# A change to a kernel

A Trainium2 kernel in Tile. Each change is traced through the code before it is run; then its result is given, and at the end why.

## The inputs

From the reference program:

~~~python
D_MODEL = 1024
BATCH = 1
SEQ = 1024
DEPTH = 1
HEAD_DIM = 64
NSA_HEADS = 8
NSA_KV = 2
NSA_REP = NSA_HEADS // NSA_KV
RWKV_HEADS = 8
NSA_WIDTH = NSA_HEADS * HEAD_DIM
RWKV_WIDTH = RWKV_HEADS * HEAD_DIM
MIX_WIDTH = NSA_WIDTH + RWKV_WIDTH
KV_WIDTH = NSA_KV * HEAD_DIM
ROPE_DIM = HEAD_DIM // 4
ROPE_THETA = 500000.0
CMP_BLOCK = 32
CMP_STRIDE = 16
CMP_HIDDEN = 256
SEL_BLOCK = 64
SEL_TOPK = 8
WINDOW = 512
Q_BLOCK = 128
DECAY_RANK = 64
ICLR_RANK = 64
RWKV_SHIFT_WIDTH = 3 * RWKV_WIDTH + DECAY_RANK + ICLR_RANK
IN_SIZES = (NSA_WIDTH, KV_WIDTH, KV_WIDTH, KV_WIDTH, KV_WIDTH, KV_WIDTH, KV_WIDTH,
            3 * NSA_HEADS, NSA_WIDTH, RWKV_SHIFT_WIDTH, RWKV_WIDTH)
IN_WIDTH = sum(IN_SIZES)
SCALE = HEAD_DIM ** -0.5
RMS_EPS = 1e-6
GN_EPS = 64e-5
NEG_INF = -1e30
FORCE_BONUS = 1e3
kernel_name = "hymba_nsa_rwkv7_hybrid"
_drawn_inputs = setup_inputs
def setup_inputs(seed: int = 0) -> dict:
    key = jax.random.key(seed)
    ks = jax.random.split(key, 24)
    f32 = jnp.float32
    def nrm(k, shape, scale):
        return jax.random.normal(k, shape, f32) * scale
    L = DEPTH
    return {
        "x": nrm(ks[0], (BATCH, SEQ, D_MODEL), 1.0),
        "norm_g": 1.0 + nrm(ks[1], (L, D_MODEL), 0.05),
        "w_in": nrm(ks[2], (L, D_MODEL, IN_WIDTH), D_MODEL ** -0.5),
        "cmp_pos_k": nrm(ks[3], (L, CMP_BLOCK, HEAD_DIM), 0.1),
        "cmp_w1_k": nrm(ks[4], (L, CMP_BLOCK * HEAD_DIM, CMP_HIDDEN), (CMP_BLOCK * HEAD_DIM) ** -0.5),
        "cmp_w2_k": nrm(ks[5], (L, CMP_HIDDEN, HEAD_DIM), CMP_HIDDEN ** -0.5),
        "cmp_pos_v": nrm(ks[6], (L, CMP_BLOCK, HEAD_DIM), 0.1),
        "cmp_w1_v": nrm(ks[7], (L, CMP_BLOCK * HEAD_DIM, CMP_HIDDEN), (CMP_BLOCK * HEAD_DIM) ** -0.5),
        "cmp_w2_v": nrm(ks[8], (L, CMP_HIDDEN, HEAD_DIM), CMP_HIDDEN ** -0.5),
        "shift_mu": jax.random.uniform(ks[9], (L, RWKV_SHIFT_WIDTH), f32),
        "decay_w0": jax.random.uniform(ks[10], (L, RWKV_WIDTH), f32, -4.0, 1.0),
        "decay_up": nrm(ks[11], (L, DECAY_RANK, RWKV_WIDTH), 0.1 * DECAY_RANK ** -0.5),
        "iclr_a0": nrm(ks[12], (L, RWKV_WIDTH), 0.5),
        "iclr_up": nrm(ks[13], (L, ICLR_RANK, RWKV_WIDTH), 0.5 * ICLR_RANK ** -0.5),
        "k_k": 0.85 + nrm(ks[14], (L, RWKV_WIDTH), 0.05),
        "k_a": 1.0 + nrm(ks[15], (L, RWKV_WIDTH), 0.05),
        "r_k": nrm(ks[16], (L, RWKV_WIDTH), 0.1),
        "gn_w": 1.0 + nrm(ks[17], (L, RWKV_WIDTH), 0.05),
        "gn_b": nrm(ks[18], (L, RWKV_WIDTH), 0.02),
        "w_out": nrm(ks[19], (L, MIX_WIDTH, D_MODEL), MIX_WIDTH ** -0.5),
        "final_g": 1.0 + nrm(ks[20], (D_MODEL,), 0.05),
    }
def setup_inputs(seed=0):
    import zlib
    import numpy as np
    out = dict(_drawn_inputs(seed))
    spreads = {}
    factors = {'cmp_pos_k': 8.0,
     'cmp_w1_k': 3.713,
     'cmp_w2_k': 3.753,
     'cmp_pos_v': 6.011,
     'decay_up': 8.0,
     'k_k': 6.378,
     'k_a': 2.952,
     'gn_w': 3.099,
     'gn_b': 7.681}
    for name, (base, spread) in spreads.items():
        noise = np.random.default_rng([zlib.crc32(name.encode()), seed]).standard_normal(out[name].shape)
        drawn = base * np.exp(spread * noise) if base else spread * noise
        out[name] = __import__('jax').numpy.asarray(drawn.astype(out[name].dtype))
    for name, factor in factors.items():
        out[name] = (out[name] * factor).astype(out[name].dtype)
    return out
~~~

## The kernel

This version passes the check below. Parts that the changes do not touch are left out, as marked.

~~~python
import math
from contextlib import ExitStack
import numpy as np
import concourse.bass as bass
import concourse.tile as tile
from concourse import mybir
from concourse.masks import make_identity
FT = mybir.dt.float32
FR = mybir.dt.float32r
BF = mybir.dt.bfloat16
I32 = mybir.dt.int32
AF = mybir.ActivationFunctionType
OP = mybir.AluOpType
AX = mybir.AxisListType
PSUM = bass.MemoryType.PSUM
DRAM = bass.MemoryType.DRAM
S = 1024
D = 1024
NEG = -1e30
C_Q, C_KC, C_VC, C_KS, C_VS, C_KW, C_VW, C_GL, C_GN, C_R = (
    0, 512, 640, 768, 896, 1024, 1152, 1280, 1304, 1816)
C_K, C_V, C_WD, C_GR = 2328, 2840, 3352, 3480
DECAY = math.exp(-0.5)
def shape_constants():
# ... lines 25 to 34 left out
    pair = np.tile(pair, (2, 1)).astype(f32)
# ... lines 36 to 61 left out
M_PAIR, M_ONES, M_CEN, M_LANE, M_END = 0, 128, 256, 384, 640
L_CM, L_IMP, L_END = 512, 1024, 1097
def trunk_kernel(ctx, tc, x, norm_g, w_in, cmp_pos_k, cmp_w1_k, cmp_w2_k, cmp_pos_v, cmp_w1_v,
# ... lines 65 to 67 left out
    V, A, G, T = nc.vector, nc.scalar, nc.gpsimd, nc.tensor
    def plain(a):
        return a.bitcast(FT) if a.dtype == FR else a
    def dma(o, i):
        return nc.sync.dma_start(plain(o), plain(i))
    def show(name, ap):
        if dbg and name in dbg:
            dma(dbg[name], ap)
    def pool(stack, name, side=None, space=None, bufs=1):
        kw = dict(name=name, bufs=bufs, reuse_waits="tile")
        if side:
            kw["side"] = side
        if space:
            kw["space"] = space
        return stack.enter_context(tc.tile_pool(**kw))
    const = ctx.enter_context(tc.tile_pool(name="const", bufs=1, side="left"))
    small = ctx.enter_context(tc.tile_pool(name="small", bufs=2, side="left"))
    dram = ctx.enter_context(tc.tile_pool(name="dram", bufs=1, space=DRAM))
    proj_stack, start_stack, rwkv_stack, elem_stack = (ExitStack() for _ in range(4))
    pj = pool(proj_stack, "pj", "left")
    jps = pool(proj_stack, "jps", "left", PSUM)
    def psJ(name="pj"):
        return jps.tile([128, 512], FT, tag="J", name=name, bufs=2)
    def st(dt=FT, name="st"):
        return pj.tile([128, 512], dt, tag="st", name=name, bufs=4)
    def mm(o, l, r, start=True, stop=True):
        return T.matmul(o, l, r, start=start, stop=stop)
    ident = const.tile([128, 128], FT, name="ident")
    make_identity(nc, ident)
    id2 = const.tile([128, 64], FT, name="id2")
    for e in range(2):
        G.tensor_copy(id2[e * 64:e * 64 + 64, :], ident[e * 64:e * 64 + 64, e * 64:e * 64 + 64])
    mi = pj.tile([128, M_LANE - M_ONES], FT, name="mi")
    ones2 = mi[:, 0:128]
    center = mi[:, 128:256]
    pair01 = pj.tile([128, 128], BF, name="pair01")
    rst = pj.tile([128, 512], BF, name="rst")
    G.memset(rst, 1.0)
    G.memset(rst.rearrange("p (c t) -> p c t", t=64)[:, :, 0:1], 0.0)
    cols = const.tile([128, 80], FT, name="cols")
    NP = 73
# ... lines 109 to 122 left out
    dv = const.tile([128, 13 + 4 * 4], FT, name="dv")
    def prepare_constants(prow):
        p = psJ("pcol")
        T.transpose(p[:, :NP], prow[:NP, :], ident[:NP, :NP])
        V.tensor_copy(cols[:, :NP], p[:, :NP])
        V.tensor_scalar(dv[:, 0:13], cols[:, 0:13], -1.0, 1.0, op0=OP.mult, op1=OP.add)
        V.tensor_scalar(dv[:, 13:21], cols[:, 13:21], 0.5, None, op0=OP.mult)
        V.tensor_scalar(dv[:, 21:25], cols[:, 25:29], -0.5, 1.0, op0=OP.mult, op1=OP.add)
        V.tensor_scalar(dv[:, 25:29], cols[:, 25:29], 0.5, None, op0=OP.mult)
    def mu(i):
        return cols[:, i:i + 1]
    def omm(i):
        return dv[:, i:i + 1]
    def hw0(f):
        return dv[:, 13 + f:14 + f]
    def ha0(f):
        return dv[:, 17 + f:18 + f]
    def kkc(f):
        return cols[:, 21 + f:22 + f]
    def ka1(f):
        return dv[:, 21 + f:22 + f]
    def ka2(f):
        return dv[:, 25 + f:26 + f]
    def rkc(f):
        return cols[:, 29 + f:30 + f]
    def gnw(f):
        return cols[:, 33 + f:34 + f]
    def gnb(f):
        return cols[:, 37 + f:38 + f]
    def rsqrt(pool, v, n, tag, wide=None):
        ii = pool.tile([128, n], I32, tag=tag + "i", name=tag + "i")
        y = pool.tile([128, n], FT, tag=tag + "y", name=tag + "y")
        a = pool.tile([128, n], FT, tag=tag + "a", name=tag + "a")
        V.tensor_scalar(ii, v.bitcast(I32), 1, None, op0=OP.arith_shift_right)
        if n == 1:
            hv = pool.tile([128, 1], FT, tag=tag + "h", name=tag + "h")
            V.tensor_scalar(hv, v, -0.5, None, op0=OP.mult)
        V.tensor_scalar(y.bitcast(I32), ii, -1.0, float(0x5F3759DF), op0=OP.mult, op1=OP.add)
        for i in range(3):
            if n == 1:
                V.scalar_tensor_tensor(a, y, hv, y, op0=OP.mult, op1=OP.mult)
            else:
                V.tensor_tensor(a, v, y, op=OP.mult)
                V.scalar_tensor_tensor(a, a, -0.5, y, op0=OP.mult, op1=OP.mult)
            if wide is None or i < 2:
                V.scalar_tensor_tensor(y, a, 1.5, y, op0=OP.add, op1=OP.mult)
            else:
                V.scalar_tensor_tensor(wide, a.unsqueeze(2).to_broadcast([128, n, 64]), 1.5,
                                       y.unsqueeze(2).to_broadcast([128, n, 64]),
                                       op0=OP.add, op1=OP.mult)
        return y
    dQ = dram.tile([512, S], FT, name="dQ")
    dU = dram.tile([128, 3, 512], FR, name="dU")
    dG = dram.tile([2, 40, S], FR, name="dG")
    dQH = dram.tile([512, S], FR, name="dQH")
    dQL = dram.tile([512, S], FR, name="dQL")
    dKHa, dKLa = dram.tile([256, S], FR, name="dKHa"), dram.tile([256, S], FR, name="dKLa")
    dKFa = dram.tile([256, S], FT, name="dKFa")
    dKH, dKL, dKF = ([t[b * 128:b * 128 + 128, :] for b in range(2)] for t in (dKHa, dKLa, dKFa))
    dKC = [dram.tile([128, S], FT, name=f"dKC{b}") for b in range(2)]
    dV = dram.tile([2, S, 128], FT, name="dV")
    dSG = dram.tile([4, 128, S], FT, name="dSG")
    dS = [dram.tile([128, 512], FT, name=f"dS{n}") for n in range(8)]
    dY = dram.tile([4, 128, S], FT, name="dY")
    dM = [dram.tile([4, 128, S], FT, name=f"dM{i}") for i in range(3)]
    dSR = dram.tile([4, 128, S], FT, name="dSR")
    hh = [pj.tile([128, 8, 512], FR, name=f"hh{i}") for i in range(2)]
    hl = [pj.tile([128, 8, 512], FR, name=f"hl{i}") for i in range(2)]
    wv = w_in.rearrange("l (k p) c -> p (l k) c", p=128)
    gt = const.tile([128, 8, 24], FT, name="gt")
    def start_stage():
        sp = pool(start_stack, "start", "right")
        sps = pool(start_stack, "startps", "right", PSUM)
        gb = sp.tile([128, D], FT, name="gb")
        xr = x.rearrange("b (n p) d -> (b n) p d", p=128)
        xts = [sp.tile([128, D], FT, name=f"x{t}") for t in range(8)]
        for c in (slice(0, 512), slice(512, D)):
            dma(xts[0][:, c], xr[0][:, c])
        dma(gb, norm_g.to_broadcast([128, D]))
        wh, wl = [], []
        raws = []
        for q in range(4):
            dma(xts[q + 1], xr[q + 1])
            raw = sp.tile([128, 2, 280], FT, name=f"vr{q}")
            for src, n, dst in ((C_VS, 128, 0), (C_VW, 152, 128)):
                dma(raw[:, :, dst:dst + n], wv[:, 2 * q:2 * q + 2, src:src + n])
            raws.append(raw)
        for t in range(5, 8):
            dma(xts[t], xr[t])
        prow = sp.tile([80, 128], FT, name="prow")
        ups = [sp.tile([128, 512], FT, name=f"up{i}") for i in range(2)]
        pair = sp.tile([128, 128], FT, name="pair")
        load_constants(prow, ups, pair)
        for raw in raws:
            h_ = sp.tile([128, 2, 280], FR, tag="vh", name="vh", bufs=4)
            l_ = sp.tile([128, 2, 280], FR, tag="vl", name="vl", bufs=4)
            A.activation(h_, raw, AF.Copy)
            G.tensor_tensor(l_, raw, h_.bitcast(FT), op=OP.subtract)
            for j in range(2):
                wh.append(h_[:, j, :])
                wl.append(l_[:, j, :])
        for t in range(8):
            xt = xts[t]
            h = sp.tile([128, D], FT, tag="h", name="h", bufs=3)
            ss = small.tile([128, 2], FT, tag="ss", name="ss", bufs=3)
            vv = small.tile([128, 1], FT, tag="vv", name="vv", bufs=3)
            parts = (slice(0, 512), slice(512, D)) if t == 0 else (slice(0, D),)
            for j, c in enumerate(parts):
                A.activation(h[:, c], xt[:, c], AF.Square, accum_out=ss[:, j:j + 1])
            V.tensor_scalar(vv, ss[:, 0:1], 1.0 / D, 1e-6, op0=OP.mult, op1=OP.add)
            if t == 0:
                V.scalar_tensor_tensor(vv, ss[:, 1:2], 1.0 / D, vv, op0=OP.mult, op1=OP.add)
            rs = rsqrt(small, vv, 1, "rs")
            for c in parts:
                V.scalar_tensor_tensor(h[:, c], xt[:, c], rs, gb[:, c], op0=OP.mult, op1=OP.mult)
            half, o = t // 4, slice((t % 4) * 128, (t % 4) * 128 + 128)
            p = sps.tile([128, 1024], FT, tag="ht", name="ht", bufs=2)
            for k in range(8):
                T.transpose(p[:, k * 128:(k + 1) * 128], h[:, k * 128:(k + 1) * 128], ident)
            pv = p.rearrange("p (k t) -> p k t", t=128)
            A.activation(hh[half][:, :, o], pv, AF.Copy)
            V.tensor_tensor(hl[half][:, :, o], pv, hh[half][:, :, o].bitcast(FT), op=OP.subtract)
        for t in range(8):
            half, o = t // 4, slice((t % 4) * 128, (t % 4) * 128 + 128)
            if t == 5:
                prepare_constants(prow)
                G.tensor_copy(pair01, pair)
            p = psJ("pv")
            for k in range(8):
                a, b = hh[half][:, k, o], hl[half][:, k, o]
                mm(p[:, :280], a, wh[k], start=(k == 0), stop=False)
                mm(p[:, :280], b, wh[k], start=False, stop=False)
                mm(p[:, :280], a, wl[k], start=False, stop=(k == 7))
            vs_ = st()
            A.activation(vs_[:, 0:256], p[:, 0:256], AF.Copy)
            dma(dV[:, t * 128:t * 128 + 128, :].rearrange("b t c -> t b c"),
                vs_[:, 0:256].rearrange("p (b c) -> p b c", b=2))
            A.activation(gt[:, t, :], p[:, 256:280], AF.Tanh, scale=0.5)
        V.tensor_scalar(gt, gt, 0.5, 0.5, op0=OP.mult, op1=OP.add)
        up = sp.tile([128, 3, 512], FR, name="up")
        for i in range(2):
            A.activation(up[:, i, :], ups[i], AF.Copy)
            r = slice(i * 64, i * 64 + 64)
            G.tensor_tensor(up[r, 2, :], ups[i][r], up[r, i, :].bitcast(FT), op=OP.subtract)
        dma(dU, up)
        ar_ = sp.tile([40, 2, S], FT, name="augr")
        dma(ar_, aug.rearrange("b p t -> p b t"))
        ag = sp.tile([40, 2, S], FR, name="aug")
        A.activation(ag, ar_, AF.Copy)
        dma(dG.rearrange("b p t -> p b t"), ag)
    def behind(later, earlier):
        if earlier is not None:
            tc.add_manual_dep(later.ins, earlier.ins.name,
                              mybir.DependencyInfo(mybir.DependencyClass.Sync,
                                                   mybir.DependencyReason.DATA), reason="buffer")
        return later
    class Group:
        def __init__(self, name, pieces, use):
            self.name, self.pieces, self.use, self.w = name, pieces, use, []
        def fetch(self, q, after=None):
            ks = slice(4 * q, 4 * q + 4)
            self.raw = pj.tile([128, 4, 128], FT, tag="wr", name=self.name + "r", bufs=1)
            for src, n, dst in self.pieces:
                behind(dma(self.raw[:, :, dst:dst + n], wv[:, ks, src:src + n]), after)
        def split(self, after=None):
            wh = pj.tile([128, 4, 128], FR, tag="wh", name=self.name + "h", bufs=3)
            wl = pj.tile([128, 4, 128], FR, tag="wl", name=self.name + "l", bufs=3)
            behind(A.activation(wh, self.raw, AF.Copy), after)
            self.w.append((wh, wl))
            return behind(V.tensor_tensor(wl, self.raw, wh.bitcast(FT), op=OP.subtract), after)
        def run(self):
            for half in range(2):
                p = psJ("p_" + self.name)
                for k in range(8):
                    wh, wl = (t[:, k % 4, :] for t in self.w[k // 4])
                    a, b = hh[half][:, k, :], hl[half][:, k, :]
                    yield mm(p, wh, a, start=(k == 0), stop=False)
                    yield mm(p, wl, a, start=False, stop=False)
                    ins = mm(p, wh, b, start=False, stop=(k == 7))
                    if k == 7:
                        self.use(p, half)
                    yield ins
    class Filler:
        def __init__(self, groups):
            self.groups, self.at, self.gen, self.i, self.cut = groups, -1, None, 0, None
        def weights(self, ins):
            if self.at + 1 == len(self.groups):
                return
            g = self.groups[self.at + 1]
            if self.i == 2:
                g.fetch(0, self.cut)
            elif self.i == 22:
                g.fetch(1, g.split(ins))
            elif self.i == 40:
                self.cut = g.split(ins)
        def step(self, n):
            while n and self.at < len(self.groups):
                if self.gen is None:
                    self.at += 1
                    if self.at == len(self.groups):
                        return
                    if self.at == 0:
                        for q in range(2):
                            self.groups[0].fetch(q)
                            self.cut = self.groups[0].split()
                    self.gen, self.i = self.groups[self.at].run(), 0
                try:
                    self.weights(next(self.gen))
                    self.i += 1
                    n -= 1
                except StopIteration:
                    self.gen = None
        def through(self, name):
            last = [g.name for g in self.groups].index(name)
            while self.at < last or (self.at == last and self.gen is not None):
                self.step(1)
    def shifted(i, outs):
        last = []
        def use(p, half):
            mt = pj.tile([128, 513], FT, tag="mt", name="mt", bufs=1)
            if half == 0:
                G.memset(mt[:, 0:1], 0.0)
            else:
                G.tensor_copy(mt[:, 0:1], last[0])
            A.activation(mt[:, 1:513], p, AF.Copy, scale=mu(i))
            if half == 0:
                last.append(small.tile([128, 1], FT, tag="last", name="last"))
                G.tensor_copy(last[0], mt[:, 512:513])
            V.scalar_tensor_tensor(outs[half], p, omm(i), mt[:, 0:512], op0=OP.mult, op1=OP.add)
        return use
    wS = pj.tile([128, S], FR, name="wS")
    aS = pj.tile([128, S], FR, name="aS")
    up_f = {}
    state = [None]
    HP = [slice(0, 64), slice(64, 128)]
    OP_ = [slice(64, 128), slice(0, 64)]
    def r2(name, bufs, shape=(128, 512), dt=FT):
        return rw.tile(list(shape), dt, tag=name, name=name, bufs=bufs)
    def e2(name, bufs, shape=(128, 512)):
        return re.tile(list(shape), FT, tag=name, name=name, bufs=bufs)
    def s2t():
        return e2("s2", 5)
    def psb1(tag, bufs=1):
        return lambda name: rps.tile([128, 512], FT, tag=tag, name=name, bufs=bufs)
    psE, psB, psN, psC, psY = psb1("E"), psb1("B", 2), psb1("N"), psb1("C"), psb1("Y")
    def v3(t, n=64):
        return t.rearrange("p (c t) -> p c t", t=n)
    FI = (slice(0, 256), slice(256, 512))
    def wkv_load(n, which=(0, 1, 2)):
        fp, qd = n // 4, n % 4
        ts_ = slice(qd * 256, qd * 256 + 256)
        rkv = U.setdefault(n, dict(rkv=[None] * 3))["rkv"]
        for i in which:
            rkv[i] = e2("mix" + "rkv"[i], 2)
            dma(rkv[i].rearrange("p (f t) -> p f t", f=2),
                dM[i].rearrange("f p t -> p f t")[:, 2 * fp:2 * fp + 2, ts_])
        if qd == 0 and 0 in which:
            up_f[fp] = rw.tile([128, 3, 256], FR, tag="up", name="up", bufs=1)
            dma(up_f[fp], dU[:, :, fp * 256:fp * 256 + 256])
    def wkv_elementwise(n):
        fp, qd = n // 4, n % 4
        r, k, _ = U[n]["rkv"]
        hs = slice(qd * 256, qd * 256 + 256)
        up = up_f[fp]
        sq = s2t()
        for fi in range(2):
            A.activation(sq[:, FI[fi]], k[:, FI[fi]], AF.Square, scale=kkc(2 * fp + fi))
        p = psE("pss")
        for c in range(4):
            mm(p[:, 2 * c:2 * c + 2], sq[:, c * 128:(c + 1) * 128], mi[:, 0:128:64])
        ss = small.tile([128, 8], FT, tag="kss", name="kss")
        V.tensor_scalar(ss, p[:, :8], 1e-24, None, op0=OP.max)
        yield
        rn = s2t()
        rsqrt(small, ss, 8, "krs", v3(rn))
        yield
        p = psE("pw")
        for fi in range(2):
            fs = slice(fi * 128, fi * 128 + 128)
            mm(p[:, FI[fi]], up[:, 0, fs], wS[:, hs], stop=False)
            mm(p[:, FI[fi]], up[0:64, 2, fs], wS[0:64, hs], start=False)
        cum = s2t()
        for fi in range(2):
            A.activation(cum[:, FI[fi]], p[:, FI[fi]], AF.Tanh, bias=hw0(2 * fp + fi), scale=0.5)
        V.tensor_scalar(cum, cum, -0.5 * DECAY, -0.5 * DECAY, op0=OP.mult, op1=OP.add)
        V.tensor_tensor_scan(cum, rst, cum, 0.0, op0=OP.mult, op1=OP.add)
        yield
        P = s2t()
        A.activation(P, cum, AF.Exp)
        iP = s2t()
        A.activation(iP, cum, AF.Exp, scale=-1.0)
        p = psE("pa_")
        for fi in range(2):
            fs = slice(fi * 128, fi * 128 + 128)
            mm(p[:, FI[fi]], up[:, 1, fs], aS[:, hs], stop=False)
            mm(p[:, FI[fi]], up[64:128, 2, fs], aS[64:128, hs], start=False)
        th = s2t()
        for fi in range(2):
            A.activation(th[:, FI[fi]], p[:, FI[fi]], AF.Tanh, bias=ha0(2 * fp + fi), scale=0.5)
# ... lines 422 to 447 left out
        PC = small.tile([128, 8], FT, tag="PC", name="PC", bufs=4)
# ... lines 449 to 461 left out
    def wkv_products(n):
# ... lines 463 to 466 left out
        dA = dram.tile([2, 2, 8, 32, 32], FT, tag="dA", name="dA", bufs=2)
        dT = dram.tile([2, 2, 8, 32, 32], FT, tag="dT", name="dT", bufs=2)
# ... lines 469 to 569 left out
    def wkv_chain(n):
# ... lines 571 to 573 left out
        py = psY("py")
        pairs = [(fi, e) for fi in range(2) for e in range(2)]
        for c in range(4):
            pc = psC("pc")
            pv = pc[:, 0:384].rearrange("p (f w) -> p f w", w=192)
            z = small.tile([128, 2, 64], FT, tag="z", name="z", bufs=1)
# ... lines 580 to 608 left out
            if c == 3:
                if n < 7:
                    sq, y = r2("nq", 1), r2("ny", 1)
                else:
                    sq = st(name="nsq")
                    y = pj.tile([128, 513], FT, tag="mt", name="ny7", bufs=1)[:, 0:512]
# ... lines 615 to 619 left out
    def wkv_norm(n):
# ... lines 621 to 626 left out
        vv = small.tile([128, 8], FT, tag="yss", name="yss")
# ... lines 628 to 647 left out
        yield
    def silu2(dst):
        def use(p, half):
            o = st(name="silu")
            A.activation(o, p, AF.Tanh, scale=0.5)
            V.scalar_tensor_tensor(o, o, 1.0, p, op0=OP.add, op1=OP.mult)
            dma(dst[:, half * 512:half * 512 + 512], o)
        return use
    def split_out(scale, dfull, dh, dl, rows0):
        def use(p, half):
            hs = slice(half * 512, half * 512 + 512)
            a, ah, al = st(FT, "spa"), st(FR, "sph"), st(FR, "spl")
            A.activation(a, p, AF.Copy, scale=scale)
            A.activation(ah, a, AF.Copy)
            V.tensor_tensor(al, a, ah.bitcast(FT), op=OP.subtract)
            dma(dfull[rows0:rows0 + 128, hs], a)
            dma(dh[rows0:rows0 + 128, hs], ah)
            dma(dl[rows0:rows0 + 128, hs], al)
        return use
    def rotate():
        ct, sn = c4([128, S], FT, "ropc"), c4([128, S], FT, "rops")
        sets = []
        for src, dh, dl in ((dQ, dQH, dQL), (dKFa, dKHa, dKLa)):
            v = src.rearrange("(h d) t -> h d t", d=64)
            n = v.shape[0] * 8
            a, w = c4([128, S], FT, "ropa"), c4([128, S], FT, "ropw")
# ... lines 674 to 676 left out
            for hf in range(2):
                rows = slice(hf * 64, hf * 64 + n)
                dma(a[rows], v[:, hf * 8:hf * 8 + 8, :])
                dma(w[rows], v[:, 8 - hf * 8:16 - hf * 8, :])
            sets.append((slice(0, 64 + n), n, a, w, dh, dl))
        for i, tb in enumerate((ct, sn)):
            for hf in range(2):
# ... lines 684 to 700 left out
    def compress(b, w1, w2):
        kc = []
        for g in range(2):
            k2 = c4([128, S], FT, "kc2")
            dma(k2[0:64, :], dKC[b][g * 64:g * 64 + 64, :])
            dma(k2[64:128, 0:1023], dKC[b][g * 64:g * 64 + 64, 1:1024])
            kc.append(k2.rearrange("p (b s) -> p s b", s=16))
        w1v = w1.rearrange("l (u p) c -> p (l u) c", p=128)
        w2t = cp.tile([128, 2, 64], FT, tag="w2", name="w2", bufs=1)
        dma(w2t, w2.rearrange("l (n p) d -> p (l n) d", p=128))
        s2 = cp.tile([128, 2, 126], FT, tag="cs2", name="cs2", bufs=1)
        def load(q):
            wt = c4([128, 4, 256], FT, "w1")
            dma(wt, w1v[:, q * 4:q * 4 + 4, :])
            return wt
        def pick(q):
            xt = cp.tile([128, 4, 2, 63], FT, tag="xc", name="xc", bufs=1)
            uh, o = q // 2, (q % 2) * 8
            pos = cols[:, 41 + 16 * b + 4 * q:45 + 16 * b + 4 * q]
            for g, en in enumerate((V, G)):
                en.tensor_tensor(xt[:, :, g, :], kc[g][:, o:o + 8:2, uh:uh + 63],
                                 pos.unsqueeze(2).to_broadcast([128, 4, 63]), op=OP.add)
            return xt
# ... lines 724 to 763 left out
    def load_keys(b):
        k1 = ka.tile([128, 2, S], FR, name=f"k1{b}")
        dma(k1[0:64], dKH[b].rearrange("(g d) t -> d g t", d=64))
        G.tensor_copy(k1[64:128], k1[0:64].bitcast(FT))
        k2 = ka.tile([104, 2, S], FR, name=f"k2{b}")
        dma(k2[0:64], dKL[b].rearrange("(g d) t -> d g t", d=64))
        dma(k2[64:104], dG[b].unsqueeze(1).to_broadcast([40, 2, S]))
        for g in range(2):
            K1[b, g], K2[b, g] = k1[:, g, :], k2[:, g, :]
    def load_values(b):
        t = ka.tile([128, 8, 128], FT, name=f"vt{b}")
        dma(t, dV[b].rearrange("(n p) c -> p n c", p=128))
        vt.append(t)
    def load_queries(i, n):
        L = {"n": n}
        qs = slice(i * 128, i * 128 + 128)
        hv = dQH.rearrange("(h d) t -> d h t", d=64)[:, :, qs]
        lv = dQL.rearrange("(h d) t -> d h t", d=64)[:, :, qs]
        L["qt"] = h2("qt", 1, (128, 4, 128))
        dma(L["qt"], dQ.rearrange("(r p) t -> p r t", p=128)[:, :, qs])
        L["q1"] = aq.tile([128, 8, 128], FR, tag="q1", name="q1", bufs=2)
        dma(L["q1"][0:64], hv)
        dma(L["q1"][64:128], lv)
        for b in range(2):
            L["q2", b] = aq.tile([104, 8, 128], FR, tag="q2", name="q2", bufs=3)
            if n == 0:
                G.tensor_copy(L["q2", b][0:64], L["q1"][0:64].bitcast(FT))
            else:
                dma(L["q2", b][0:64], hv)
        return L
    def compressed(i, L):
# ... lines 795 to 800 left out
        m8 = sm.tile([128, 8], FT, tag="m8", name="m8")
        s8 = p.rearrange("p (h c) -> p h c", c=64)
        V.tensor_reduce(m8, s8, axis=AX.X, op=OP.max)
        pe = h2("pc", 2, (128, 8, 64))
        V.tensor_tensor(pe, s8, m8.unsqueeze(2).to_broadcast([128, 8, 64]), op=OP.subtract)
        A.activation(pe, pe, AF.Exp)
        z8 = sm.tile([128, 8], FT, tag="z8", name="z8")
# ... lines 808 to 811 left out
        gv = gt[:, i, :].rearrange("p (h b) -> p h b", b=3)[:, :, 0]
        pw = h2("pc", 2, (128, 4, 2, 64))
        if i >= 4:
            V.tensor_tensor(pe, pe, z8.unsqueeze(2).to_broadcast([128, 8, 64]), op=OP.mult)
            sp = sm.tile([128, 2, 68], FT, tag="sp", name="sp")
# ... lines 817 to 821 left out
            im = sm.tile([128, 2, 16], FT, tag="im", name="im")
            hf_ = sm.tile([128, 2, 16], FT, tag="imh", name="imh")
# ... lines 824 to 829 left out
            for g in range(2):
                t8 = sm.tile([128, 8], FT, tag="t8", name="t8")
                V.max(t8, im[:, g, :])
                sl = sm.tile([128, 16], FT, tag="sl", name="sl")
# ... lines 834 to 837 left out
        else:
            pg = sm.tile([128, 8], FT, tag="pg", name="pg")
# ... lines 840 to 846 left out
        yield
        pct = h2("pc", 2)
        A.activation(pct, p, AF.Copy)
        p = psM("poc")
        for g in range(2):
            gs = slice(g * 64, g * 64 + 64)
            mm(p[gs, :], vc[gs, :], pct[gs, :])
        L["oc"] = h2("oc", 2)
        A.activation(L["oc"], p, AF.Copy)
        show(f"oc{i}", L["oc"])
        yield
    def span(i, b):
        return 0 if b == 0 else max(0, i - 4)
    def row_max(i, b, L):
        k0 = span(i, b)
        nk = i + 1 - k0
        edge = b == 1 and i >= 4
        lo = k0 + 1 if edge else k0
        q1 = L["q1"]
        bm = sm.tile([128, 8, 16], FT, tag="bm", name="bm")
        for g in range(2):
            for kt, mask in ((i, TRI),) + (((k0, EDGE),) if edge else ()):
                p = psS("pd")
                mm(p, identb, maskb[:, mask:mask + 1, :].to_broadcast([128, 4, 128]), stop=False)
                for r in range(4):
                    mm(p[:, r * 128:(r + 1) * 128], q1[:, g * 4 + r, :],
                       K1[b, g][:, kt * 128:(kt + 1) * 128], start=False, stop=(r == 3))
                j = 2 * (kt - k0)
                V.tensor_reduce(bm[:, g * 4:g * 4 + 4, j:j + 2],
                                p.rearrange("p (r b c) -> p r b c", b=2, c=64), axis=AX.X, op=OP.max)
                yield
        for c0 in range(lo, i, 4):
            w = min(4, i - c0)
            n = 4 // w
            for h0 in range(0, 8, n):
                p = psS("ps")
                for h in range(h0, h0 + n):
                    mm(p[:, (h - h0) * w * 128:(h - h0 + 1) * w * 128], q1[:, h, :],
                       K1[b, h // 4][:, c0 * 128:(c0 + w) * 128])
                j = 2 * (c0 - k0)
                V.tensor_reduce(bm[:, h0:h0 + n, j:j + 2 * w],
                                p[:, :n * w * 128].rearrange("p (h b c) -> p h b c", h=n, c=64),
                                axis=AX.X, op=OP.max)
                yield
        nm = nmt[b][L["n"] % 2]
        if b == 0 and i < 4:
            G.memset(nm[:, 64:96], 0.0)
        if b == 0 and i >= 4:
            for g in range(2):
                v = bm[:, g * 4:g * 4 + 4, :2 * nk]
                V.tensor_tensor(v, v, nm[:, 64 + 16 * g:64 + 16 * g + 2 * nk].unsqueeze(1)
                                .to_broadcast([128, 4, 2 * nk]), op=OP.add)
        V.tensor_reduce(nm[:, 96:104], bm[:, :, :2 * nk], axis=AX.X, op=OP.max, negate=True)
        p = psM("pnm")
        T.transpose(p[:104, :128], nm, ident)
        V.tensor_tensor(L["q2", b][64:104], p[64:104, None, :128].to_broadcast([40, 8, 128]),
                        rowsel[64:104, :].unsqueeze(2).to_broadcast([40, 8, 128]), op=OP.mult)
        yield
    def row_max_pieces(i, b):
        k0 = span(i, b)
        edge = b == 1 and i >= 4
        n = 4 if edge else 2
        for c0 in range(k0 + 1 if edge else k0, i, 4):
            n += 8 // (4 // min(4, i - c0))
        return n + 1
    class Branch:
        def __init__(self, i, b, L):
            self.i, self.b, self.L = i, b, L
            self.k0 = span(i, b)
            self.nk = i + 1 - self.k0
            self.pr, self.acc, self.po = {}, None, None
        def scores(self, kt):
            i, b, L = self.i, self.b, self.L
            w = slice((self.k0 + kt) * 128, (self.k0 + kt + 1) * 128)
            mask = TRI_T if kt == self.nk - 1 else EDGE_T if b == 1 and i >= 4 and kt == 0 else None
            pr = self.pr[kt] = h2("prob", 3, (128, 1024))
            for g in range(2):
                gh = slice(g * 4, g * 4 + 4)
# ... lines 925 to 946 left out
        def finish(self):
            i, b, L = self.i, self.b, self.L
            zz = sm.tile([128, 2, 4], FT, tag="zz", name="zz")
# ... lines 950 to 956 left out
            rr = sm.tile([128, 4, 2], FT, tag="rr", name="rr")
# ... lines 958 to 985 left out
    def load_w_out():
        wn = w_out.rearrange("l (n x) c -> (l n) x c", x=512)
        for half in range(2):
            hs = slice(half * 512, half * 512 + 512)
            for k in (4, 5, 6, 7, 0, 1, 2, 3):
                raw = f4([128, D], FT, "wor")[:, 0:512]
                if k < 4:
                    for g in range(2):
                        r0 = g * 256 + k * 64
                        behind(dma(raw[g * 64:g * 64 + 64, :], wn[0, r0:r0 + 64, hs]), last_exp[0])
                else:
                    behind(dma(raw, wn[1, (k - 4) * 128:(k - 3) * 128, hs]), last_exp[0])
                if half == 0:
                    wo_h[k], wo_l[k] = w4([128, D], FR, "woh"), w4([128, D], FR, "wol")
                A.activation(wo_h[k][:, hs], raw, AF.Copy)
                G.tensor_tensor(wo_l[k][:, hs], raw, wo_h[k][:, hs].bitcast(FT), op=OP.subtract)
                yield
    xr = x.rearrange("b (n p) d -> (b n) p d", p=128)
    orr = out.rearrange("b (n p) d -> (b n) p d", p=128)
    mix = {}
    def split_mix(i, k0, src):
        mh, ml = mix[i]
        A.activation(mh[:, k0:k0 + 4, :], src, AF.Copy)
        V.tensor_tensor(ml[:, k0:k0 + 4, :], src, mh[:, k0:k0 + 4, :].bitcast(FT), op=OP.subtract)
    def mix_rwkv(i):
        qs = slice(i * 128, i * 128 + 128)
        mix[i] = [at.tile([128, 8, 128], FR, tag=n, name=n, bufs=2) for n in ("mh", "ml")]
        yr, sr = a2("yr", 1, (128, 4, 128)), a2("sg", 2, (128, 4, 128))
        dma(yr, dY.rearrange("f p t -> p f t")[:, :, qs])
        dma(sr, dSR.rearrange("f p t -> p f t")[:, :, qs])
        G.tensor_tensor(yr, yr, sr, op=OP.mult)
        A.activation(yr, yr, AF.Copy, scale=0.5)
        split_mix(i, 4, yr)
    def output(i, tags=(0, 0)):
# ... lines 1020 to 1022 left out
        ss = sm.tile([128, 2], FT, tag="oss", name="oss")
# ... lines 1024 to 1037 left out
        vv = sm.tile([128, 1], FT, tag="ovv", name="ovv")
# ... lines 1039 to 1048 left out
    start_stage()
    start_stack.close()
    rw = pool(rwkv_stack, "rw", "right")
    rps = pool(rwkv_stack, "rps", "right", PSUM)
    re = pool(elem_stack, "re", "right")
    def g_rkv(f, i):
        ts = [None, None]
        sh = shifted(i * 4 + f, ts)
        def use(p, half):
            t = ts[half] = st(name="mix")
            sh(p, half)
            dma(dM[i][f, :, half * 512:half * 512 + 512], t)
        return Group("rkv"[i] + str(f), [((C_R, C_K, C_V)[i] + f * 128, 128, 0)], use)
# ... lines 1062 to 1064 left out
        def use(p, half):
            t = ts[half] = st()
            sh(p, half)
            hs = slice(half * 512, half * 512 + 512)
            lo = st(FR)
            A.activation(t[0:64], t[0:64], AF.Tanh)
            for r, o, d in ((HP[0], HP[1], wS), (HP[1], HP[0], aS)):
                A.activation(d[r, hs], t[r], AF.Copy)
                V.tensor_tensor(lo[r], t[r], d[r, hs].bitcast(FT), op=OP.subtract)
                dma(d[o, hs], lo[r])
        return Group("wda", [(C_WD, 128, 0)], use)
    def g_gr(f):
        return Group(f"gr{f}", [(C_GR + f * 128, 128, 0)], silu2(dSR[f]))
    def g_kc(b):
        def use(p, half):
            a = st(name="kca")
            A.activation(a, p, AF.Copy)
            dma(dKC[b][:, half * 512:half * 512 + 512], a)
        return Group(f"kc{b}", [((C_KC, C_VC)[b], 128, 0)], use)
    def g_k(b):
        return Group(("ks", "kw")[b], [((C_KS, C_KW)[b], 128, 0)], split_out(1.0, dKF[b], dKH[b], dKL[b], 0))
    def g_q(r):
        return Group(f"q{r}", [(C_Q + r * 128, 128, 0)], split_out(0.125, dQ, dQH, dQL, r * 128))
    def g_gn(r):
        return Group(f"gn{r}", [(C_GN + r * 64, 64, 0), (C_GN + 256 + r * 64, 64, 64)], silu2(dSG[r]))
    groups = ([g_wda()] + [g_rkv(f, i) for f in range(4) for i in range(3)] + [g_kc(0), g_kc(1)]
              + [g_k(0), g_k(1)] + [g_q(r) for r in range(4)] + [g_gn(r) for r in range(4)]
              + [g_gr(r) for r in range(4)])
    groups = {g.name: g for g in groups}
    filler = Filler([groups[n] for n in
                     ("wda k0 k1 r0 r1 v0 v1 r2 k2 r3 k3 v2 v3 kc0 kc1 ks kw q0 q1 q2 q3 "
                      "gn1 gn0 gn2 gn3 gr0 gr1 gr2 gr3").split()])
    U = {}
    gate = {}
    def piece(gen):
        with ExitStack() as s_:
            s_.enter_context(tc.high_priority(offset=100000))
            for ins in gate.values():
                s_.enter_context(tc.issue_after(ins.ins))
            return next(gen, None)
    def whole(gen):
        with tc.high_priority(offset=100000):
            for _ in gen:
                pass
    def weave(n, sides, quota):
        chain = wkv_chain(n)
        for j in range(12):
            with tc.high_priority(offset=200000):
                next(chain)
            filler.step(quota // 2)
            for gen in sides.get(j, ()):
                piece(gen)
            filler.step(quota - quota // 2)
        whole(chain)
    TRI, EDGE, TRI_T, EDGE_T = range(4)
    maskb = const.tile([128, 4, 128], BF, name="maskb")
    cmb = const.tile([128, 8, 64], BF, name="cmb")
    kcD = const.tile([128, 2, 2, 64], FT, name="kcD")
    vc = const.tile([128, 64], FT, name="vc")
    cmp_stack = ExitStack()
    def c4(shape, dt, name):
        return cp.tile(shape, dt, tag="c4", name=name, bufs=6)
    def load_masks():
        for h, (m, src) in enumerate(((maskb.rearrange("p a b -> p (a b)"), 0),
                                      (cmb.rearrange("p a b -> p (a b)"), L_CM))):
            lc = st(name="lc")
            dma(lc, late[:, src:src + 512])
            G.tensor_copy(m, lc)
    def open_keys():
        nonlocal cp
        elem_stack.close()
        cp = pool(cmp_stack, "cp", "right")
    cp = None
    filler.through("r1")
    for n in range(2):
        wkv_load(n, (0, 1))
    elem = wkv_elementwise(0)
    for _ in range(7):
        piece(elem)
    whole(wkv_products(0))
    filler.through("v1")
    for n in range(2):
        wkv_load(n, (2,))
    whole(elem)
    whole(wkv_values(0))
    filler.through("r2")
    whole(wkv_elementwise(1))
    filler.through("k2")
    prod = wkv_products(1)
    whole(prod)
    filler.through("r3")
    whole(wkv_inverse(0))
    filler.through("k3")
    load_masks()
    E = mybir.EngineType
    with tc.manual_schedule(engines={E.PE, E.Pool}):
        keys = []
        nxt_elem = wkv_load(2) or wkv_elementwise(2)
        def call(f):
            f()
            yield
        for n in range(8):
            sides = {}
            def side(gen, *steps):
                for j in steps:
                    sides.setdefault(j, []).append(gen)
            elem = nxt_elem
            if n < 7:
                side(wkv_values(n + 1), 0, 1)
                inv = wkv_inverse(n + 1)
            if n < 6:
                side(elem, *((0, 1, 2, 3, 3, 4, 5, 8) if n == 0 else (0, 1, 2, 3, 4, 5, 8)))
            if 0 < n < 7:
                side(prod, 0, 1, 2, 3, 4, 5)
            if n > 0:
                side(wkv_norm(n - 1), 0, 2, 4)
            if n < 6:
                prod = wkv_products(n + 2)
                side(prod, 6, 7, 7, 10, 11)
            if n < 5:
                def ahead(n=n):
                    if n == 1:
                        filler.through("v3")
                    wkv_load(n + 3)
                nxt_elem = wkv_elementwise(n + 3)
                side(call(ahead), 2)
                side(nxt_elem, 11)
            if n < 7:
                side(inv, 9, 10, 11)
            if n == 6:
                side(call(open_keys), 1)
                def begin(gen):
                    keys.append(gen)
                    next(gen)
                def nxt(k, *steps):
                    for j in steps:
                        side(call(lambda: next(keys[k])), j)
                side(call(lambda: (filler.through("q3"), begin(rotate()))), 1)
                nxt(0, 6, 7, 8, 9)
                side(call(lambda: begin(compress(0, cmp_w1_k, cmp_w2_k))), 9)
            if n == 7:
                nxt(1, 0, 1, 2, 3, 4, 5)
                side(call(lambda: begin(compress(1, cmp_w1_v, cmp_w2_v))), 3)
                nxt(2, 6, 7, 8, 9, 10, 11)
            weave(n, sides, (7, 7, 7, 8, 8, 8, 7, 7)[n])
        for g in keys:
            assert next(g, None) is None
        norm = wkv_norm(7)
        next(norm)
        next(norm)
    cmp_stack.close()
    rwkv_stack.close()
    ka = pool(ctx, "ka", "right")
    sm = pool(ctx, "sm", "right", bufs=2)
    ps = pool(ctx, "ps2", "right", PSUM)
    def psb(tag, bufs):
        return lambda name: ps.tile([128, 512], FT, tag=tag, name=name, bufs=bufs)
    psT, psS, psM = psb("T", 2), psb("S", 2), psb("M", 2)
    PEQ = {mybir.EngineType.PE}
    nmt = [[ka.tile([128, 104], FT, name=f"nm{b}{j}") for j in range(2)] for b in range(2)]
    for b in range(2):
        for j in range(2):
            G.memset(nmt[b][j][:, 0:96], 0.0)
    identb = ka.tile([128, 128], BF, name="identb")
    V.tensor_copy(identb, ident)
    ones64 = ka.tile([128, 64], FT, name="ones64")
    G.memset(ones64, 1.0)
    keep = ka.tile([128, L_END - L_IMP], FT, name="keep")
    impb, row31, rowsel = keep[:, 0:64], keep[:, 64:65], keep[:, 65:73]
    aq_stack = ExitStack()
    aq = pool(aq_stack, "aq", "right")
    def h2(name, bufs, shape=(128, 512)):
        return aq.tile(list(shape), FT, tag=name, name=name, bufs=bufs)
    TILES = (1, 5, 4, 3, 6, 2, 7, 0)
    with tc.manual_schedule(engines=PEQ):
        L = load_queries(TILES[0], 0)
        dma(keep, late[:, L_IMP:])
        load_keys(0)
        load_keys(1)
        L1 = load_queries(TILES[1], 1)
        comp, rm0, rm1 = compressed(TILES[0], L), row_max(TILES[0], 0, L), row_max(TILES[0], 1, L)
        com1 = compressed(TILES[1], L1)
        filler.step(26)
        for gen, n in ((norm, 10), (comp, 10), (rm0, 5), (rm0, 5), (comp, 5), (rm0, 5), (rm0, 5),
                       (comp, 5), (rm1, 5), (com1, 5), (rm1, 5), (rm1, 5), (rm1, 5), (rm0, 8),
                       (com1, 5), (rm1, 5), (com1, 10)):
            next(gen)
            filler.step(n)
            if gen is comp and n == 5 and not vt:
                load_values(0)
                load_values(1)
        for gen in (norm, comp, rm0, rm1, com1):
            assert next(gen, None) is None
        filler.through("gr3")
    proj_stack.close()
    at = pool(ctx, "at", "left")
    pso = pool(ctx, "pso", "left", PSUM)
    def psO(name):
        return pso.tile([128, 512], FT, tag="O", name=name, bufs=1)
    def psP(name):
        return pso.tile([128, 512], FT, tag="P", name=name, bufs=1)
    def a2(name, bufs, shape=(128, 512)):
        return at.tile(list(shape), FT, tag=name, name=name, bufs=bufs)
    def f4(shape, dt, name):
        return at.tile(shape, dt, tag="f4", name=name, bufs=2)
    def w4(shape, dt, name):
        return at.tile(shape, dt, tag="w4", name=name, bufs=16)
    fg = a2("fg", 1, (128, D))
    dma(fg, final_g.unsqueeze(0).to_broadcast([128, D]))
    outs = [output(i, (0, n > 5)) for n, i in enumerate(TILES)]
    class Side:
        def __init__(self):
            self.pieces = []
        def add(self, gen, n, start=0.0, stop=1.0):
            for k in range(n):
                self.pieces.append((start + (stop - start) * (k + 0.5) / n, len(self.pieces), gen))
        def at(self, gen, steps, nk):
            for k in steps:
                self.pieces.append((min(0.95, k / nk), len(self.pieces), gen))
        def emit(self, upto):
            self.pieces.sort(key=lambda x: x[:2])
            while self.pieces and self.pieces[0][0] <= upto:
                next(self.pieces.pop(0)[2], None)
    late_values = []
    def run(br, side):
        for kt in range(br.nk):
            br.scores(kt)
            late_values.append((br, kt))
            side.emit((kt + 0.6) / br.nk)
            if len(late_values) > 1:
                u, k = late_values.pop(0)
                u.values(k)
            side.emit((kt + 1) / br.nk)
    before = None
    wout = load_w_out()
    with tc.manual_schedule(engines=PEQ):
        for n, i in enumerate(TILES):
            if n == 7:
                L1 = None
            elif n:
                j = TILES[n + 1]
                L1 = load_queries(j, n + 1)
            else:
                j = TILES[1]
            for b in range(2):
                side = Side()
                br = Branch(i, b, L)
                if before is not None:
                    side.at(before.finish(), (1.2, 1.6, 3.0) if br.nk > 1 else (0.61, 0.61, 0.95), br.nk)
                if b == 0:
                    if n:
                        side.add(row_max(i, 1, L), row_max_pieces(i, 1), 0.0, 0.8)
                    if 0 < n < 7:
                        side.add(compressed(j, L1), 3, 0.0, 0.9)
                elif n < 7:
                    side.add(row_max(j, 0, L1), row_max_pieces(j, 0), 0.0, 0.8)
                if (n, b) in ((0, 1), (1, 0), (1, 1), (2, 0)):
                    side.add(wout, (2 if n == 0 else 4 if n == 1 else 6), 0.0, 0.8)
                if n > 1:
                    side.add(outs[n - 2], 8, 0.0 if br.nk > 1 else 0.3)
                if b == 0 and n:
                    mix_rwkv(TILES[n - 1])
                if b == 1 and n == 7:
                    mix_rwkv(i)
                run(br, side)
                before = br
            L = L1
        u, k = late_values.pop(0)
        u.values(k)
        fin = before.finish()
        for m, o in enumerate(outs[6:]):
            for k, _ in enumerate(o):
                if m == 0 and k in (4, 6, 12):
                    next(fin)
    aq_stack.close()
_INS = ['x', 'norm_g', 'w_in', 'cmp_pos_k', 'cmp_w1_k', 'cmp_w2_k', 'cmp_pos_v', 'cmp_w1_v',
        'cmp_w2_v', 'shift_mu', 'decay_w0', 'decay_up', 'iclr_a0', 'iclr_up', 'k_k', 'k_a', 'r_k',
        'gn_w', 'gn_b', 'w_out', 'final_g']
_CONST = ['rope', 'misc', 'late', 'aug']
_OUTS = [((1, 1024, 1024), 'float32')]
def kernel(**inputs):
    import concourse.bacc as _bacc
    from concourse.bass_utils import run_bass_kernel_spmd as _run
    nc = _bacc.Bacc("TRN2", target_bir_lowering=False, num_devices=1)
    arrays, args = {}, []
    given = {**{n: inputs[n] for n in _INS}, **shape_constants()}
    for name in _INS + _CONST:
        a = np.ascontiguousarray(given[name])
        arrays[f"in_{name}_dram"] = a
        args.append(nc.dram_tensor(f"in_{name}_dram", a.shape, mybir.dt.from_np(a.dtype),
                                   kind="ExternalInput").ap())
    for i, (shape, dtype) in enumerate(_OUTS):
        dt = mybir.dt.from_np(np.dtype(dtype))
        args.append(nc.dram_tensor(f"out_{i}_dram", shape, dt, kind="ExternalOutput").ap())
    with tile.TileContext(nc, schedule_with_timeline_sim=True) as tc:
        with ExitStack() as ctx:
            trunk_kernel(ctx, tc, *args)
    r = _run(nc, [arrays], core_ids=[0])
    return r.results[0]["out_0_dram"]
~~~

## The check

Each version is built for the chip and then run in the instruction-level simulator with its race detector on. The run must end, and the outputs must be finite and agree with the reference within bounds. A version can fail by a data race, a semaphore race, a deadlock, NaN or inf, wrong values, a read of memory that it has not written, or a refusal by the build. The simulator fills memory that was never written with NaN and refuses most reads of bytes that still belong to an earlier tile. Tile gives a tile its slot at its first write; tiles of one tag take their slots in the order in which the code first writes them, while other ready work may be reordered; a deadlock over slots is found when the kernel is built. The race detector takes semaphore waits and drains, with what follows from them, as order. Queue order serves between TensorE's matmuls and transposes, except in the row-tile case below; on another engine it does not order a compute instruction's write after an earlier compute instruction's read, whatever the distance. It also counts as data races, when nothing orders them, two engines on one PSUM bank and 32-partition quadrant, reads included; two matmuls from different row tiles of one tiling mode into one bank and quadrant; and two Pool instructions in which different Q7 cores both read or both write the same 16 partitions, the cores being counted from each operand's start partition. A wait on an engine's compute instruction covers its earlier compute instructions. Most reads of SBUF or PSUM bytes last written under another tensor's name are refused, padding included.

## Change 1, to the kernel above

~~~diff
--- before.py
+++ after.py
@@ -279,7 +279,17 @@
     class Group:
         def __init__(self, name, pieces, use):
             self.name, self.pieces, self.use, self.w = name, pieces, use, []
+            self.early = []
+        def fetch_all(self, place):
+            for q in range(2):
+                t = place.tile([128, 4, 128], FT, name=f"{self.name}e{q}")
+                for src, n, dst in self.pieces:
+                    dma(t[:, :, dst:dst + n], wv[:, 4 * q:4 * q + 4, src:src + n])
+                self.early.append(t)
         def fetch(self, q, after=None):
+            if self.early:
+                self.raw = self.early[q]
+                return
             ks = slice(4 * q, 4 * q + 4)
             self.raw = pj.tile([128, 4, 128], FT, tag="wr", name=self.name + "r", bufs=1)
             for src, n, dst in self.pieces:
@@ -1233,29 +1243,34 @@
     impb, row31, rowsel = keep[:, 0:64], keep[:, 64:65], keep[:, 65:73]
     aq_stack = ExitStack()
     aq = pool(aq_stack, "aq", "right")
+    early_stack = ExitStack()
+    early = pool(early_stack, "early", "right")
     def h2(name, bufs, shape=(128, 512)):
         return aq.tile(list(shape), FT, tag=name, name=name, bufs=bufs)
     TILES = (1, 5, 4, 3, 6, 2, 7, 0)
     with tc.manual_schedule(engines=PEQ):
+        for name in ("gr2", "gr3"):
+            groups[name].fetch_all(early)
         L = load_queries(TILES[0], 0)
         dma(keep, late[:, L_IMP:])
         load_keys(0)
         load_keys(1)
         L1 = load_queries(TILES[1], 1)
         comp, rm0, rm1 = compressed(TILES[0], L), row_max(TILES[0], 0, L), row_max(TILES[0], 1, L)
-        com1 = compressed(TILES[1], L1)
+        com1, rm2 = compressed(TILES[1], L1), row_max(TILES[1], 0, L1)
         filler.step(26)
         for gen, n in ((norm, 10), (comp, 10), (rm0, 5), (rm0, 5), (comp, 5), (rm0, 5), (rm0, 5),
                        (comp, 5), (rm1, 5), (com1, 5), (rm1, 5), (rm1, 5), (rm1, 5), (rm0, 8),
-                       (com1, 5), (rm1, 5), (com1, 10)):
+                       (com1, 4), (rm1, 4), (com1, 4)) + ((rm2, 3),) * 11:
             next(gen)
             filler.step(n)
             if gen is comp and n == 5 and not vt:
                 load_values(0)
                 load_values(1)
-        for gen in (norm, comp, rm0, rm1, com1):
+        for gen in (norm, comp, rm0, rm1, com1, rm2):
             assert next(gen, None) is None
         filler.through("gr3")
+    early_stack.close()
     proj_stack.close()
     at = pool(ctx, "at", "left")
     pso = pool(ctx, "pso", "left", PSUM)
@@ -1316,7 +1331,7 @@
                         side.add(row_max(i, 1, L), row_max_pieces(i, 1), 0.0, 0.8)
                     if 0 < n < 7:
                         side.add(compressed(j, L1), 3, 0.0, 0.9)
-                elif n < 7:
+                elif 0 < n < 7:
                     side.add(row_max(j, 0, L1), row_max_pieces(j, 0), 0.0, 0.8)
                 if (n, b) in ((0, 1), (1, 0), (1, 1), (2, 0)):
                     side.add(wout, (2 if n == 0 else 4 if n == 1 else 6), 0.0, 0.8)
~~~

### Trace

1. The diff, in order.
 - `Group`: adds `self.early = []` and `fetch_all(place)`, which makes two FT tiles [128, 4, 128] per group and loads them by DMA. `fetch` returns early with `self.raw = self.early[q]` when the list is filled.
 - Before the attention preamble: a pool `early` on the right side, opened above `aq`.
 - In the preamble: `fetch_all` for `gr2` and `gr3` (four tiles, 2 KiB per partition each); `rm2 = row_max(TILES[1], 0, L1)`; new step counts and `((rm2, 3),) * 11`; `rm2` joins the closing assert loop; `early_stack.close()` after `filler.through("gr3")`.
 - In the main loop: `elif n < 7` becomes `elif 0 < n < 7`, so the row maximum of `TILES[1]`, branch 0, is no longer scheduled while n is 0.

2. Does `gr2` or `gr3` already hold a `wr` tile when `fetch_all` runs? After `through("q3")` in weave n = 6, j = 1, the filler gets 4 steps there, then 10 × 7 = 70, then 12 × 7 = 84 in n = 7: 158 in all. A group has 2 × 8 × 3 = 48 yields, so `gn1`, `gn0`, `gn2` are done (144) and `gn3` stands at 14. `gr2` is fetched only from inside `gr1`'s run, first at `self.i == 2`, so `early` is filled by then. This closes on `weights`, which touches only `self.groups[self.at + 1]`.

3. Are the early bytes written before being read? `fetch_all` writes `t[:, :, dst:dst + n]` with `pieces` equal to `[(C_GR + f * 128, 128, 0)]`, so columns 0 to 127 of all four k slices are covered. `split` reads them by `A.activation(wh, self.raw, AF.Copy)` and by `V.tensor_tensor`. Both reads are on the same tile name, so Tile orders them after the DMA. For q = 0, `early[0]` holds k slices 0 to 3; for q = 1, `early[1]` holds 4 to 7. `self.w` receives them in that order. Values stay the same.

4. The dropped `behind(..., after)` on these fetches: that edge delayed a DMA into the single `wr` slot. The early tiles have their own slots, and the `split` edges remain in `behind(A.activation(wh, self.raw, AF.Copy), after)`. Nothing shared loses a wait here.

5. Pool nesting: `aq` is opened, then `early`; `early_stack.close()` comes before `proj_stack.close()` (left side) and long before `aq_stack.close()`. The order is last in, first out. The right side grows by 8 KiB per partition; its total cannot be formed, because tiles in left-out lines share the space.

6. Filler budget: from 14 in `gn3`, 34 + 4 × 48 = 226 steps remain. The preamble gives 26 + 83 + 12 + 33 = 154; `through("gr3")` does the other 72. No group is skipped.

7. How often must `rm2` be advanced? `TILES[1]` is 5 and b is 0, so `span` gives k0 = 0, `nk = 6`, `edge = False`, `lo = 0`.
 - Diagonal loop: two values of g, one key tile each (kt = 5), so yields 1 and 2.
 - `for c0 in range(lo, i, 4)` is `range(0, 5, 4)`: c0 = 0 and c0 = 4.
 - c0 = 0: w = 4, n = 1, h0 runs 0 to 7, giving yields 3 to 10.
 - c0 = 4: w = min(4, 1) = 1, n = 4, h0 = 0 and 4, giving yields 11 and 12.
 - The tail (`nm`, transpose, write of `L["q2", b][64:104]`) ends at yield 13.
 `row_max_pieces(5, 0)` agrees: 2 + 8 + 2 + 1 = 13.

8. How often is it advanced? The list holds eleven entries. The closing loop adds one: `assert next(gen, None) is None`. Each `yield` in `row_max` is bare, so it hands back None, and the assert cannot tell a yield from exhaustion. Twelve advances result, and the generator stops at yield 12, just before the tail.

9. Check of this count against the passing code: `rm0` is `row_max(1, 0)`, with 2 + 2 + 1 = 5 yields (c0 = 0, w = 1, n = 4), and the list holds `rm0` five times: four at 5 and one at 8. `rm1` also has k0 = 0, five yields and five entries. So existing entries match piece counts, and the assert there only meets exhaustion. For `rm2`, 13 are needed and 12 are given.

10. Could another line run the tail later? `rm2` is named only in the list and the assert tuple. The old main loop built `row_max(j, 0, L1)` with j = `TILES[1]` when n = 0, b = 1; `elif 0 < n < 7` now excludes that. At n = 1, b = 0 the side holds `row_max(i, 1, L)` for branch 1 only, and b = 1 works for j = `TILES[2]`. So rows 64 to 103 of `L["q2", 0]` for tile 5 get no write.

11. Who else writes those bytes? `load_queries(5, 1)` does only `dma(L["q2", b][0:64], hv)`. The tile is [104, 8, 128]. Tag `q2` has three slots, and first writes go tile-1 b0, tile-1 b1, tile-5 b0: this is the third slot, not used before under that tag. Whatever lies there is either unwritten (NaN fill) or left by an earlier right-side pool such as `rw`, under another name.

12. Is it read? `Branch(5, 0, L).scores` at n = 1 is partly left out, so its operand lines are not visible. The printed structure shows the purpose, though: `K2` is [104, 2, S], with rows 64 to 103 loaded from `dG`, matching `q2`'s 104 rows, and `row_max` writes exactly `q2[64:104]`. These rows carry the masks and the negated maxima to the scores and have no other consumer printed. A matmul contracting over 104 partitions reads them.

13. Remaining places. The `bm` tag has two bufs: `rm2`'s first write comes after all five `rm0` pieces, so that slot can be released. `rm2` follows `com1`'s last listed entry, and Tile tracks the `nmt` tile's writes. `psS` use is the same as before, in PE order. No cycle shows among these.

14. Weighing: the missing thirteenth piece holds on every schedule, since it is fixed while the Python code runs. The build has no printed check that would stop it; the extra 8 KiB is only a possibility. The first consequence should be the score matmul of tile 5, branch 0, reading rows 64 to 103 of a `q2` tile that nobody wrote. The simulator should refuse that as a read of unwritten or foreign bytes; NaN in an output is the second candidate.

Verdict before the run: it reads memory that it has not written, or goes out of bounds (chance of passing: 3 in 100).

### Result

The version read memory that it had not written, or went out of bounds.

~~~text
RuntimeError: Attempt to read data for sbuf tensor q2_6530 (id: 803) accessed memory that's potentially conflicting with
  - up_2773 (line 390, 
~~~

## Trying a fix

Steps 7, 8 and 11 found it: `q2_6530` is the tensor read, evidently tile 5's branch 0, whose rows 64 to 103 stay unwritten; `up_2773` (line 390, list then cut) is the earlier `rw` tile there. Two more `rm2` entries supply the tail.

~~~diff
--- before.py
+++ after.py
@@ -1262,5 +1262,5 @@
         for gen, n in ((norm, 10), (comp, 10), (rm0, 5), (rm0, 5), (comp, 5), (rm0, 5), (rm0, 5),
                        (comp, 5), (rm1, 5), (com1, 5), (rm1, 5), (rm1, 5), (rm1, 5), (rm0, 8),
-                       (com1, 4), (rm1, 4), (com1, 4)) + ((rm2, 3),) * 11:
+                       (com1, 4), (rm1, 4), (com1, 4)) + ((rm2, 3),) * 13:
             next(gen)
             filler.step(n)
~~~

Thirteen entries reach the yield after the write of `L["q2", b][64:104]`, so the closing `next` meets exhaustion. The preamble then takes 26 + 83 + 12 + 39 = 160 of the 226 filler steps, leaving 66 for `through("gr3")`. No SBUF tile is added, and the layout already built. The tail takes one more `psM` slot, which earlier pieces release. What remains is a second fault that the refused read hid, perhaps in left-out lines. Chance of passing: 88 in 100.

The patched version passed the check.

The run confirms that thirteen entries cure the fault; the patched version was not run on a chip. Nothing is given up. That the reader is tile 5's branch 0 rests on left-out `scores` lines. The forecast's "160 of the 226 filler steps, leaving 66" is false: 155 remain, the entries use them up, and `through("gr3")` adds none. The `keys` assert has the same form; it has the same blind spot if the yields of `rotate` and `compress`, which stand in left-out lines, are bare.

## Why change 1 failed

The rule comes from the check: most reads of bytes last written under another tensor's name are refused, so every row that a matmul reads needs a writer. Before the change, `side.add(row_max(j, 0, L1), row_max_pieces(j, 0), 0.0, 0.8)` took the number of advances from the loops' own arithmetic. A chip would likely be harmed (not run): stale bytes of earlier tiles would stand in for the masks and maxima.

The trace in hindsight. The verdict was right. Steps 7, 8 and 10 decided it: 13 pieces, 12 advances, no later writer. The message confirms step 11's guess of an earlier pool "such as `rw`", and step 14's choice of a refusal over NaN.

Step 2 is false in "`gn3` stands at 14". Its 158 steps are counted rightly, but they start at 23 in `gn0`, not at the start of `gn1`. `through("k3")` overshoots by one, and weaves 0 to 5 add 540, so `through("q3")` does nothing. By the preamble 709 steps follow `k3`: 672 reach the end of `gn3`, and `gr0` stands at 37. The conclusion that `gr2` is unfetched holds. Step 6's "226 steps remain" and "72" are then false: in the failing version 155 remain and `through("gr3")` supplies 1. In the patched version the preamble asks for 160, so the filler ends in the twelfth `rm2` entry.

Step 12 rested on left-out `scores` lines.

To carry over. When a change schedules a generator by a fixed list of advances and drops its old call, count its yields against the entries, and note that `next(gen, None) is None` does not prove exhaustion when yields are bare.
